# Two-layer attention and gated-scan mixer with memory attention and routed experts

A Trainium2 kernel in raw Bass, and a series of changes to it. Each change is traced through the code, then its result is given.

The kernel runs two layers over 256 tokens: layer 0 mixes with neighbourhood attention, layer 1 with a chunked gated scan, both attend to a memory, and both end in a mixture of 32 experts. Each engine has its own program, and semaphores alone order them. The sync engine streams weights into a ring of six 4096-column slots, plus two more in the arena; each transfer outside the further rounds counts 16 on its slot's `ring_in`, and refills wait for `ring_used`, which the tensor engine raises after its last read. The tensor engine writes the eight banks of `ps`, while the scalar and vector engines evacuate them, form the softmax, norm and routing values, and signal back. Experts run in groups of four over twelve fills, and further rounds run only when an expert receives more than 32 tokens.

## The inputs

The reference program's inputs, by name, type and shape:

~~~text
x: float32 [1, 256, 1024]
mem: float32 [1, 256, 1024]
mem_norm: float32 [1024]
final_norm: float32 [1024]
norm_mix: float32 [2, 1024]
norm_ffn: float32 [2, 1024]
w_mem_kv: float32 [2, 1024, 512]
w_out: float32 [2, 1024, 1024]
na_w_in: float32 [1, 1024, 2560]
na_rpb: float32 [1, 12, 15, 31]
gla_w_in: float32 [1, 1024, 2592]
gla_gate_up: float32 [1, 2, 16, 384]
gla_gate_bias: float32 [1, 2, 384]
gla_out_norm: float32 [1, 192]
moe_w_group: float32 [2, 1024, 4]
moe_b_group: float32 [2, 4]
moe_w_router: float32 [2, 1024, 32]
moe_b_router: float32 [2, 32]
moe_w1: float32 [2, 32, 1024, 512]
moe_w3: float32 [2, 32, 1024, 512]
moe_w2: float32 [2, 32, 512, 1024]
~~~

## The kernel

This version passes the check below. Parts that the changes do not touch are left out, as marked.

~~~python
from contextlib import ExitStack
import concourse.bass as bass
from concourse import mybir
F32 = mybir.dt.float32
I32 = mybir.dt.int32
ALU = mybir.AluOpType
ACT = mybir.ActivationFunctionType
AX_X = mybir.AxisListType.X
P = 128
D = 1024
T = 256
TT = T // P
KC = D // P
EPS = 1e-6
GRID = 64
DH = 64
MIX = 768
NPAIR = 6
MPAIR = 2
RPB_H, RPB_W = 15, 31
NA_DR = 6
HG, DK, DV, CH = 4, 96, 192, 64
NCH = T // CH
NG, EG = 4, 8
NE = NG * EG
FF = 512
E4 = 4
CAP = 32
NQ = NE // E4
SELS = 2 * NQ + 2
FILLS = 12
SLOT = 4096
RSLOTS = 6
SLOTS = 8
PAIRS = NQ // 2
LAPS = 2 * FILLS // SLOTS
BIG = 1e30
C_ID, C_ONE, C_TRI, C_IOTA, C_IOTAM, C_THR, C_NAM, C_MF, C_MB = 0, 128, 256, 384, 416, 448, 456, 520, 584
C_END = 648
NBANK = {0: (0, 2), 1: (4, 6), 2: (4, 6), 3: (0, 2), 4: (6, 0)}
KVB, WOB, OB, KSTB, RTB = (0, 2), ((0, 2), (4, 2)), (2, 0), (0, 1, 7, 6), (0, 4)
i_xs = {0: 0, 1: 1, 3: 2}
N1 = NPAIR + MPAIR
SMALL = 16 * 16
# ... lines 45 to 63 left out
def build(nc, x, mem, mem_norm, final_norm, norm_mix, norm_ffn, w_mem_kv, w_out, na_w_in, na_rpb, gla_w_in,
          gla_gate_up, gla_gate_bias, gla_out_norm, moe_w_group, moe_b_group, moe_w_router, moe_b_router,
          moe_w1, moe_w3, moe_w2, consts, out):
    with ExitStack() as ctx:
        def sb(name, shape, dt=F32):
            return ctx.enter_context(nc.sbuf_tensor(name, shape, dt))
        def sem(name):
            return ctx.enter_context(nc.semaphore(name))
# ... lines 72 to 90 left out
        ARENA = 15360
# ... lines 92 to 103 left out
        ps = ctx.enter_context(nc.psum_tensor("ps", [P, 8, 512], F32))
# ... lines 105 to 110 left out
        v0 = cut(4608, TT, MIX)
        qk = cut(6144, 2, 2, T)
        mqT0 = cut(7168, MPAIR, T)
        prob0 = cut(7680, 2, TT, T)
        pT0 = xs[:, 0, :].rearrange("p (h a k) -> p h a k", h=2, a=TT)
        memT = cut(ARENA - 2048, KC, T)
        v1 = cut(0, TT, MIX)
        g1 = cut(1536, TT, MIX)
        qT = cut(3072, HG, T, parts=DK)
        kT = cut(4096, HG, T, parts=DK)
        bcum = cut(5120, 2, HG * T, parts=DK)
        qi = cut(7168, 2, HG * T, parts=DK)
        ki = cut(9216, 2, HG * T, parts=DK)
        qs = cut(11264, 2, HG * T, parts=DK)
        ks = cut(13312, 2, HG * T, parts=DK)
        mqT1 = mixT[:, 6:8, :]
        prob1 = mixT[:, 0:4, :].rearrange("p (h a) k -> p h a k", h=2)
        pT1 = cut(3072, 2, TT, T)
        ksT = xs[:, :, :].rearrange("p a d -> p (a d)")[:, 0:2 * TT * HG * DK].rearrange(
            "p (d a h c) -> p d a h c", d=2, a=TT, h=HG)
        rT = xs[0:32, :, :].rearrange("p a d -> p (a d)")[:, 1792:2048]
        amask = cut(3072, 2, HG, TT, CH)
        asum = cut(4096, HG, TT, CH)
        state = cut(5120, 2, 3, HG, DV, parts=DK)
        sig1 = cut(13312, TT, MIX)
        ppos = cut(0, TT, NE + E4)
        wtok = cut(80, TT, NE + E4)
        sel = cut(160, TT, E4, CAP)
        selw = cut(416, TT, E4, CAP)
        selwT = cut(672, TT, P)
        xsel = cut(928, KC, P)
        sg = cut(1952, FF)
        act = cut(2464, FF)
        actT = cut(2976, FF // P, P)
        yb = cut(3488, D)
        lg = cut(4512, TT, NG + NE)
        t4a = cut(4600, TT, NG)
        goh = cut(4608, TT, NG)
        gpen = cut(4616, TT, NG)
        me = cut(4624, TT, NE)
        oh1 = cut(4688, TT, NE)
        oh2 = cut(4752, TT, NE)
        t32a = cut(4816, TT, NE)
        t32b = cut(4880, TT, NE)
        msk = cut(4944, TT, NE)
        sc = cut(5008, 16, TT)
        cmp8 = cut(5040, 8)
        ntmp = cut(5048, 2)
        mixT_as_tokens = mixT[:, :, :].rearrange("p c t -> p (c t)").rearrange("p (a d) -> p a d", a=TT)
        fin = hT[:, :, :].rearrange("p c t -> p (c t)").rearrange("p (a d) -> p a d", a=TT)
        fnorm = mixT[:, 0:4, :].rearrange("p c t -> p (c t)")
        arena_slots = cut(5120, SLOTS - RSLOTS, SLOT)
        sqj = hT[:, :, :].rearrange("p c t -> p (c t)")
        def norm_src(i):
            return mixT_as_tokens if i == 0 else xres
        s_x, s_mem, s_cst, s_rpb, s_small = sem("x_in"), sem("mem_in"), sem("const_in"), sem("rpb_in"), sem("small_in")
        s_gain = sem("gains_in")
        s_gup0 = sem("gup_zeroed")
        s_scrap = sem("scrap_written")
        s_fn = sem("final_norm_in")
        s_out = sem("out_written")
        ring_in = [sem(f"ring_in{i}") for i in range(SLOTS)]
        ring_used = sem("ring_used")
        dchain = sem("dve_chain")
        sp_spare = sem("sp_spare")
        fin_ready = sem("final_ready")
        next_round = sem("next_round")
        n_sq = sem("squares")
        n_var = sem("variance")
        n_sd = sem("deviation")
        n_xs = sem("scaled")
        n_tr = sem("transposed")
        n_hT = sem("normed")
        kv_mm = [sem(f"memkv_mm{i}") for i in range(2)]
        kv_cp = [sem(f"memkv_cp{i}") for i in range(2)]
        v_mm = [sem(f"v_mm{i}") for i in range(2)]
        v_cp = [sem(f"v_cp{i}") for i in range(2)]
        mq_cp = [sem(f"mq_cp{i}") for i in range(2)]
        qk_mm, qk_cp = sem("qk_mm"), sem("qk_cp")
        at_sc = sem("scores")
        at_mx = sem("negmax")
        at_ex = sem("exps")
        at_p = sem("probs")
        at_tr = sem("probsT_mm")
        at_pT = sem("probsT")
        at_o = sem("pv_mm")
        at_oT = sem("mixT")
        s_mask = sem("rpb_masked")
        res = [sem(f"mixed{i}") for i in range(2)]
        wo_mm = sem("wout_tile0")
        mq_mm = sem("mq_mm")
        r_mm, r_cp, z_mm, z_sb = sem("rank_mm"), sem("rank_cp"), sem("z_mm"), sem("z_biased")
        gq_mm, gq_cp = sem("gla_qk_mm"), sem("gla_qk_cp")
        g_mm, g_cp, g_ex = sem("g_mm"), sem("g_cp"), sem("g_sigmoid")
        l_na, l_ex, l_ln = sem("neg_abs"), sem("ls_exp"), sem("ls_ln")
        d_b, d_mid, d_last = sem("b_cum"), sem("b_minus_mid"), sem("last_minus_b")
        e_done = sem("decay_exps")
        q_in, k_in, q_st, k_st = sem("q_intra"), sem("k_intra"), sem("q_state"), sem("k_state")
        kst_mm, kst_cp = sem("k_stateT_mm"), sem("k_stateT")
        a_mm, a_cp = sem("a_mm"), sem("a_masked")
        u_mm, u_st = sem("u_mm"), sem("state_ready")
        o_mm, o_sq, o_var, o_sd, o_mix = sem("o_mm"), sem("o_squares"), sem("o_variance"), sem("o_dev"), sem("o_mix")
        m_tr, m_cp = sem("mix_tr"), sem("mix_cp")
        resets = sem("scan_resets")
        rt_mm = [sem(f"logits{i}") for i in range(2)]
        rt_d = [sem(f"exp_in{i}") for i in range(2)]
        rt_e = [sem(f"exp_out{i}") for i in range(2)]
        rt_m = [sem(f"routed{i}") for i in range(2)]
        rt_p = [sem(f"positions{i}") for i in range(2)]
        rt_n = [sem(f"rounds{i}") for i in range(2)]
        moe_done = [sem(f"moe_done{i}") for i in range(2)]
        class Quads:
            def __init__(self, tag):
                self.sel_ready = sem(f"sel_ready_{tag}")
                self.selT_mm = sem(f"selT_mm_{tag}")
                self.gathered = sem(f"gathered_{tag}")
                self.xsel_ready = sem(f"xsel_ready_{tag}")
                self.selwT_ready = sem(f"selwT_ready_{tag}")
                self.exp_done = sem(f"exp_done_{tag}")
                self.silu = sem(f"silu_{tag}")
                self.act_ready = sem(f"act_ready_{tag}")
                self.actT_mm = sem(f"actT_mm_{tag}")
                self.actT_ready = sem(f"actT_ready_{tag}")
                self.yb_ready = sem(f"yb_ready_{tag}")
                self.scattered = sem(f"scattered_{tag}")
                self.added = sem(f"added_{tag}")
        PRE0 = 10
        B1 = PRE0 + NQ * FILLS + 1
        PRE1 = B1 + 10
        def rows(w, c0, c1):
            return w.rearrange("(p k) n -> p k n", k=KC)[:, :, c0:c1]
        def slot_view(slot):
            return ring[:, slot * SLOT:(slot + 1) * SLOT] if slot < RSLOTS else arena_slots[:, slot - RSLOTS, :]
        def region(slot, off, n, k):
            a = ring[:, slot * SLOT + off:slot * SLOT + off + n * k]
            return a.rearrange("p (k n) -> p k n", k=k)
        win0, win1 = na_w_in[0], gla_w_in[0]
        KV_FILL = FILLS
        kvw = [region(0, 0, 512, KC),
               slot_view((PRE0 + KV_FILL) % SLOTS).rearrange("p (k n) -> p k n", k=KC)]
        vw0 = region(1, 0, MIX, KC)
        mqw0 = region(1, MIX * KC, 256, KC)
        qkw = [[region(3 + p // 2, (p % 2) * 2048 + t * 1024, P, KC) for t in range(2)] for p in range(NPAIR)]
        wow = [[region(s, 0, D, 4) for s in (0, 1)], [region(s, 0, D, 4) for s in (3, 4)]]
        rw1 = region(3, 0, 288, KC)
        qkw1 = [[region(4, (3 * t + j) * P * KC, P, KC) for j in range(3)] for t in range(2)]
        vgw1 = region(0, 0, 2 * MIX, KC)
        wo_src = [[w_out[l][512 * i:512 * i + 512, :].rearrange("(c p) n -> p c n", p=P) for i in range(2)]
                  for l in range(2)]
        stream0 = [(0, 0, kvw[0], rows(w_mem_kv[0], 0, 512)),
                   (1, 0, vw0, rows(win0, 2 * MIX, 3 * MIX)),
                   (2, 0, mqw0, rows(win0, 3 * MIX, 3 * MIX + 256))]
        for p in range(NPAIR):
            for t in range(2):
                stream0.append((3 + p // 2, 0, qkw[p][t], rows(win0, t * MIX + p * P, t * MIX + p * P + P)))
        stream0 += [(0, 1, wow[0][0], wo_src[0][0]), (1, 3, wow[0][1], wo_src[0][1])]
        stream1 = [(3, B1 - 7, rw1, rows(win1, 3 * MIX, 3 * MIX + 288)),
                   *[(5, B1 - 5, qkw1[t][j][:, :, c0:c0 + n], rows(win1, t * HG * DK + w0, t * HG * DK + w0 + n))
                     for t in range(2) for j in range(3) for c0, w0, n in ((0, j * DK, DK), (DK, 3 * DK + 32 * j, 32))],
                   (2, B1, vgw1, rows(win1, MIX, 3 * MIX)),
                   (3, B1 + 1, wow[1][0], wo_src[1][0]),
                   (4, B1 + 3, wow[1][1], wo_src[1][1])]
        count = [0] * SLOTS
        arrive0, arrive1 = [], []
        for slot, _, _, _ in stream0:
            count[slot] += 16
            arrive0.append((ring_in[slot], count[slot]))
        base0 = list(count)
        for n in range(NQ * FILLS + 1):
            count[(PRE0 + n) % SLOTS] += 16
        for slot, _, _, _ in stream1:
            count[slot] += 16
            arrive1.append((ring_in[slot], count[slot]))
        base1 = list(count)
        first, more = Quads("first"), Quads("more")
        class Run:
            def __init__(self, sig, slot0, ring_in, ring_used, in_base, used_base):
                self.sig, self.slot0, self.ring_in, self.ring_used = sig, slot0, ring_in, ring_used
                self.in_base, self.used_base = in_base, used_base
            def fill(self, pair, n):
                slot = (self.slot0 + n) % SLOTS
                return slot, pair * (LAPS * 16) + ((n // SLOTS + 1) * 16 + self.in_base[slot])
            def used(self, pair, n):
                return pair * (2 * FILLS) + (self.used_base + n)
        main = [Run(first, PRE0 % SLOTS, ring_in, ring_used, base0, PRE0),
                Run(first, 5, ring_in, ring_used, base1, PRE1)]
        more_in, more_used = [sem(f"more_in{i}") for i in range(SLOTS)], sem("more_used")
        extra = Run(more, 0, more_in, more_used, [0] * SLOTS, SLOTS)
        w1v = [moe_w1[l].rearrange("e (p k) f -> p e (k f)", k=KC) for l in range(2)]
        w3v = [moe_w3[l].rearrange("e (p k) f -> p e (k f)", k=KC) for l in range(2)]
        w2v = [moe_w2[l].rearrange("e (j p) n -> j p e n", p=P) for l in range(2)]
        def rounds(eng, l):
            hi = eng.value_load(nround[0:1, l:l + 1], min_val=0, max_val=(l + 1) * (T // CAP - 1))
            return (eng.value_load(nround[0:1, 0:1], min_val=0, max_val=T // CAP - 1) if l else 0), hi
        def small_loads():
            loads = [(gnorm[:], gla_out_norm[0:1, :].to_broadcast([P, DV])),
                     (gcol[:, 3, :], norm_mix[1].rearrange("(p k) -> p k", k=KC))]
            for l in range(2):
                loads += [(gcol[:, 2 + 2 * l, :], norm_ffn[l].rearrange("(p k) -> p k", k=KC)),
                          (wlog[:, l, :, 0:NG], moe_w_group[l].rearrange("(p k) n -> p k n", k=KC)),
                          (wlog[:, l, :, NG:NG + NE], moe_w_router[l].rearrange("(p k) n -> p k n", k=KC)),
                          (rbias[:, l, 0:NG], moe_b_group[l:l + 1, :].to_broadcast([P, NG])),
                          (rbias[:, l, NG:NG + NE], moe_b_router[l:l + 1, :].to_broadcast([P, NE]))]
            for d in range(2):
                loads += [(gup[16 * d:16 * d + 16, d, :], gla_gate_up[0, d])]
            assert SMALL == 16 * (len(loads) + 2)
            return loads
        block = ctx.enter_context(nc.Block())
        @block.sync
        def _(sp):
            sp.dma_start(mixT_as_tokens, mem[0].rearrange("(a p) d -> p a d", p=P)).then_inc(s_mem, 16)
            sp.dma_start(xres[:], x[0].rearrange("(a p) d -> p a d", p=P)).then_inc(s_x, 16)
            def fill(stream):
                for slot, need, dst, src in stream:
                    if need:
                        sp.wait_ge(ring_used, need)
                    sp.dma_start(dst, src).then_inc(ring_in[slot], 16)
            def quad_fills(rn, l, pair, g, n0):
                for f in range(FILLS):
                    slot, _ = rn.fill(pair, n0 + f)
                    sp.wait_ge(rn.ring_used, rn.used(pair, n0 + f - SLOTS + 1))
                    dst = slot_view(slot).rearrange("p (e n) -> p e n", e=E4)
                    if f < 8:
                        src = (w1v, w3v)[f // 4][l][:, bass.ds(g * E4, E4), (f % 4) * 1024:(f % 4) * 1024 + 1024]
                    else:
                        src = w2v[l][f - 8][:, bass.ds(g * E4, E4), :]
                    sp.dma_start(dst, src).then_inc(rn.ring_in[slot], 16)
            def experts(l):
                with sp.Fori(0, PAIRS - 1 if l == 0 else PAIRS) as pair:
                    for s in range(2):
                        quad_fills(main[l], l, pair, pair * 2 + s, s * FILLS)
                if l == 0:
                    last = PAIRS - 1
                    quad_fills(main[0], 0, last, NQ - 2, 0)
                    slot, _ = main[0].fill(last, KV_FILL)
                    sp.wait_ge(ring_used, main[0].used(last, KV_FILL - SLOTS + 1))
                    sp.dma_start(kvw[1], rows(w_mem_kv[1], 0, 512)).then_inc(ring_in[slot], 16)
                    quad_fills(main[0], 0, last, NQ - 1, FILLS + 1)
                sp.wait_ge(rt_n[l], 1)
                lo, hi = rounds(sp, l)
                with sp.If(hi > lo):
                    sp.wait_ge(ring_used, (B1, PRE1 + NQ * FILLS)[l])
                    with sp.Fori(lo, hi) as r:
                        with sp.Fori(0, PAIRS) as pair:
                            for s in range(2):
                                quad_fills(extra, l, r * PAIRS + pair, pair * 2 + s, s * FILLS)
                    sp.wait_ge(moe_done[l], 1)
                    sp.sem_inc(sp_spare, 1)
            sp.sem_inc(more_used, SLOTS)
            fill(stream0)
            experts(0)
            fill(stream1)
            experts(1)
            sp.wait_ge(s_out, 32)
        @block.gpsimd
        def _(pool):
            nc.gpsimd.memset(gup[:], 0.0).then_inc(s_gup0, 1)
            pool.wait_ge(s_gup0, 1)
            pool.wait_ge(ring_in[1], 16)
            for r in range(2):
                for i in range(NA_DR):
                    src = bass.AP(tensor=na_rpb.tensor, offset=na_rpb.offset + (i + 5 - r) * RPB_W + 15 - (GRID - 1),
                                  ap=[[1, GRID], [RPB_H * RPB_W, 2 * NPAIR], [1, GRID]])
                    pool.dma_start(rpbt[64 * r:64 * r + 64, :, i, :], src).then_inc(s_rpb, 16)
            pool.wait_ge(s_cst, 16)
            pool.wait_ge(s_rpb, 16 * 2 * NA_DR)
            rows_of = rpbt.rearrange("p h i c -> p (h i) c")
            nc.gpsimd.tensor_tensor(rows_of, rows_of, cst[:, C_NAM:C_NAM + GRID].unsqueeze(1).to_broadcast(
                [P, 2 * NPAIR * NA_DR, GRID]), ALU.add).then_inc(s_mask, 1)
            for dst, src in small_loads():
                pool.dma_start(dst, src).then_inc(s_small, 16)
            with nc.allow_non_contiguous_dma(reason="768 gate biases, feature on the partition"):
                for d in range(2):
                    pool.dma_start(gbias[:, d, :], gla_gate_bias[0, d].rearrange("(h p) -> p h", p=DK)).then_inc(s_small, 16)
            pool.wait_ge(moe_done[0], 1)
            kc = ks.rearrange("p d (n c) -> p d n c", c=CH)
            nc.gpsimd.memset(ks, 1.0).then_inc(resets, 1)
            pool.wait_ge(resets, 1)
            nc.gpsimd.memset(kc[:, 0, :, 0:1], 0.0).then_inc(resets, 1)
            nc.gpsimd.memset(kc[:, 1, :, CH - 1:CH], 0.0).then_inc(resets, 1)
        @block.tensor
        def _(pe):
            def arrived(a):
                pe.wait_ge(*a)
            def keep_warm(n, bank):
                for _ in range(n):
                    pe.matmul(ps[:, bank, :], ident, cst[:, 0:512], start=True, stop=True)
            def transpose_tile(i, src, a, bank):
                for k in range(KC):
                    t = pe.transpose(ps[:, bank + k // 4, (k % 4) * P:(k % 4) * P + P], src[:, a, k::KC], ident)
                t.then_inc(n_tr, 1)
            def transposes(i, src):
                for a in range(TT):
                    pe.wait_ge(n_xs, TT * i_xs[i] + a + 1)
                    transpose_tile(i, src, a, NBANK[i][a])
            def mem_kv(l):
                w = kvw[l]
                if l == 0:
                    arrived(arrive0[0])
                else:
                    slot, there = main[0].fill(PAIRS - 1, KV_FILL)
                    pe.wait_ge(ring_in[slot], there)
                for m in range(MPAIR):
                    for k in range(KC):
                        t = pe.matmul(ps[:, KVB[l], m * T:(m + 1) * T], w[:, k, m * P:(m + 1) * P], memT[:, k, :],
                                      start=k == 0, stop=k == KC - 1)
                t.then_inc(kv_mm[l], 1)
                for a in range(TT):
                    for k in range(KC):
                        t = pe.matmul(ps[:, KVB[l] + 1, a * 256:a * 256 + 256], memT[:, k, a * P:(a + 1) * P], w[:, k, 256:512],
                                      start=k == 0, stop=k == KC - 1)
                t.then_inc(ring_used, 1)
            def token_rows(w, n0, a, half, bank):
                for k in range(KC):
                    t = pe.matmul(ps[:, bank, 0:384], hT[:, k, a * P:(a + 1) * P],
                                  w[:, k, n0 + 384 * half:n0 + 384 * half + 384], start=k == 0, stop=k == KC - 1)
                return t
            def scores(l, p, q_of, k_of):
                for a in range(TT):
                    for h in range(2):
                        r = slice(64 * h, 64 * h + 64)
                        t = pe.matmul(ps[:, 2 + h, a * T:(a + 1) * T], q_of[r, a * P:(a + 1) * P], k_of[r, :],
                                      start=True, stop=True)
                t.then_inc(at_sc, 1)
            def probs_T(n, prob):
                pe.wait_ge(at_p, n + 1)
                for h in range(2):
                    for a in range(TT):
                        for kt in range(TT):
                            t = pe.transpose(ps[:, 4 + h, kt * T + a * P:kt * T + a * P + P],
                                             prob[:, h, a, kt * P:(kt + 1) * P], ident)
                t.then_inc(at_tr, 1)
            def weighted(n, pT, v_of):
                pe.wait_ge(at_pT, n + 1)
                for h in range(2):
                    for kt in range(TT):
                        t = pe.matmul(ps[64 * h:64 * h + 64, 6, 0:T], v_of(h, kt), pT[:, h, kt, :],
                                      start=kt == 0, stop=kt == TT - 1)
                t.then_inc(at_o, 1)
            def out_proj(l, a, chunks, last):
                for c in chunks:
                    for half in range(2):
                        t = pe.matmul(ps[:, WOB[l][a] + half, :], mixT[:, c, a * P:(a + 1) * P],
                                      wow[l][c // 4][:, c % 4, 512 * half:512 * half + 512],
                                      start=c == 6, stop=c == last)
                return t
            def logits(l, a):
                pe.wait_ge(s_small, SMALL)
                pe.wait_ge(n_hT, TT * (2 * l + 2) + a + 1)
                for k in range(KC):
                    t = pe.matmul(ps[:, RTB[l], a * 64:a * 64 + NG + NE], hT[:, k, a * P:(a + 1) * P], wlog[:, l, k, :],
                                  start=k == 0, stop=k == KC - 1)
                return t
            def route(l):
                rb = RTB[l]
                logits(l, 1).then_inc(rt_mm[l], 1)
                keep_warm(5, 7)
                pe.wait_ge(rt_m[l], 1)
                pe.matmul(ps[:, rb + 1, 0:NE], tri, msk[:, 0, :], start=True, stop=True)
                pe.matmul(ps[:, rb + 1, NE:2 * NE], ones, msk[:, 0, :], start=True, stop=False)
                pe.matmul(ps[:, rb + 1, NE:2 * NE], tri, msk[:, 1, :], start=False, stop=True).then_inc(rt_p[l], 1)
                pe.matmul(ps[:, rb + 2, 0:NE], ones, msk[:, 0, :], start=True, stop=False)
                pe.matmul(ps[:, rb + 2, 0:NE], ones, msk[:, 1, :], start=False, stop=True).then_inc(rt_p[l], 1)
            def quad(rn, c, pair, n0, sel_count, warm=0):
                pe.wait_ge(rn.sig.sel_ready, sel_count)
# ... lines 476 to 484 left out
                for f in range(8):
                    if f % 2 == 0 and f < 4:
                        pe.wait_ge(rn.sig.xsel_ready, c * 2 + f // 2 + 1)
                    slot, there = rn.fill(pair, n0 + f)
                    pe.wait_ge(rn.ring_in[slot], there)
                    for kk in range(2):
                        k = 2 * (f % 4) + kk
                        for e in range(E4):
                            o = e * 1024 + kk * FF
                            t = pe.matmul(ps[32 * e:32 * e + 32, 4 + f // 4, :], xsel[:, k, 32 * e:32 * e + 32],
                                          slot_view(slot)[:, o:o + FF], start=k == 0, stop=k == KC - 1, tile_position=(0, 32 * e))
                    t.then_inc(rn.ring_used, 1)
                pe.wait_ge(rn.sig.act_ready, c + 1)
                for j in range(4):
                    t = pe.transpose(ps[:, 3, j * P:(j + 1) * P], act[:, j * P:(j + 1) * P], ident)
                t.then_inc(rn.sig.actT_mm, 1)
                pe.wait_ge(rn.sig.actT_ready, c + 1)
                for j in range(4):
                    keep_warm(warm, 2)
                    f = 8 + j
                    slot, there = rn.fill(pair, n0 + f)
                    pe.wait_ge(rn.ring_in[slot], there)
                    for half in range(2):
                        for e in range(E4):
                            o = e * D + half * 512
                            t = pe.matmul(ps[32 * e:32 * e + 32, 6 + half, :], actT[:, j, 32 * e:32 * e + 32],
                                          slot_view(slot)[:, o:o + 512], start=j == 0, stop=j == 3, tile_position=(0, 32 * e))
                    t.then_inc(rn.ring_used, 1)
                pe.wait_ge(rn.sig.selwT_ready, c + 1)
                pe.wait_ge(rn.sig.yb_ready, c * 2 + 2)
                for a in range(TT):
                    for half in range(2):
                        t = pe.matmul(ps[:, 4 + 2 * a + half, :], selwT[:, a, :], yb[:, half * 512:half * 512 + 512],
                                      start=True, stop=True)
                    t.then_inc(rn.sig.scattered, 1)
            def experts(l):
                with pe.Fori(0, PAIRS - 1) as pair:
                    for s in range(2):
                        quad(main[l], pair * 2 + (l * NQ + s), pair, s * FILLS, pair * 4 + (l * SELS + 1 + 2 * s))
                last = PAIRS - 1
                quad(main[l], l * NQ + NQ - 2, last, 0, l * SELS + 2 * NQ - 3)
                if l == 0:
                    mem_kv(1)
                    pe.wait_ge(kv_cp[1], 2)
                quad(main[l], l * NQ + NQ - 1, last, FILLS + (l == 0), l * SELS + 2 * NQ - 1, 2)
                if l == 0:
                    keep_warm(6, 2)
                pe.wait_ge(rt_n[l], 1)
                lo, hi = rounds(pe, l)
                with pe.If(hi > lo):
                    with pe.Fori(lo, hi) as r:
                        with pe.Fori(0, PAIRS) as pair:
                            for s in range(2):
                                quad(extra, r * NQ + pair * 2 + s, r * PAIRS + pair, s * FILLS,
                                     r * SELS + pair * 4 + (2 * s + 1))
            def v_na(p):
                return lambda h, kt: v0[:, kt, p * P + 64 * h:p * P + 64 * h + 64]
            def v_mem(l, m):
                return lambda h, kt: vm[:, l, kt, m * P + 64 * h:m * P + 64 * h + 64]
            pe.wait_ge(s_cst, 16)
            transposes(0, mixT_as_tokens)
            transposes(1, xs)
            pe.wait_ge(n_hT, TT)
            mem_kv(0)
            pe.wait_ge(n_hT, TT * 2)
            arrived(arrive0[2])
            for m in range(MPAIR):
                for k in range(KC):
                    t = pe.matmul(ps[:, 2, m * T:(m + 1) * T], mqw0[:, k, m * P:(m + 1) * P], hT[:, k, :],
                                  start=k == 0, stop=k == KC - 1)
            t.then_inc(mq_mm, 1)
            pe.wait_ge(mq_cp[0], 1)
            pe.wait_ge(kv_cp[0], 2)
            scores(0, 0, mqT0[:, 0, :], kTm[:, 0, 0, :])
            arrived(arrive0[1])
            for m in range(MPAIR):
                if m == 1:
                    pe.wait_ge(v_cp[0], 1)
                token_rows(vw0, 0, m, 0, 0)
                t = token_rows(vw0, 0, m, 1, 1)
                t.then_inc((v_mm[0], ring_used)[m], m + 1)
                probs_T(m, prob0)
                if m == 0:
                    scores(0, 1, mqT0[:, 1, :], kTm[:, 0, 1, :])
                else:
                    pe.wait_ge(at_oT, 1)
                weighted(m, pT0, v_mem(0, m))
            pe.wait_ge(v_cp[0], TT)
            for p in range(NPAIR):
                n = MPAIR + p
                if p % 2 == 0:
                    arrived(arrive0[3 + 2 * p + 3])
                if p >= 2:
                    pe.wait_ge(qk_cp, 2 * (p - 1))
                for t_ in range(2):
                    for k in range(KC):
                        t = pe.matmul(ps[:, p % 2, t_ * T:(t_ + 1) * T], qkw[p][t_][:, k, :], hT[:, k, :],
                                      start=k == 0, stop=k == KC - 1)
                t.then_inc(qk_mm if p % 2 == 0 else ring_used, 1)
                if p >= 1:
                    probs_T(n - 1, prob0)
                pe.wait_ge(qk_cp, 2 * (p + 1))
                scores(0, n, qk[:, p % 2, 0, :], qk[:, p % 2, 1, :])
                if p >= 1:
                    pe.wait_ge(at_oT, n - 1)
                    weighted(n - 1, pT0, v_na(p - 1))
            arrived(arrive0[15])
            arrived(arrive0[16])
            pe.wait_ge(at_oT, N1 - 2)
            out_proj(0, 0, (6, 7, 0, 1, 2, 3), 5)
            probs_T(N1 - 1, prob0)
            pe.wait_ge(at_oT, N1 - 1)
            out_proj(0, 0, (4,), 5)
            weighted(N1 - 1, pT0, v_na(NPAIR - 1))
            out_proj(0, 1, (6,), 5)
            pe.wait_ge(at_oT, N1)
            out_proj(0, 0, (5,), 5).then_inc(ring_used, 2)
            out_proj(0, 1, (7, 0, 1, 2), 5)
# ... lines 603 to 660 left out
            def out_gate(i):
                if i >= 2:
                    pe.wait_ge(g_cp, i - 1)
                t = token_rows(vgw1, MIX, i // 2, i % 2, i % 2)
                t.then_inc(g_mm, 1)
# ... lines 666 to 723 left out
            def mix_columns(a):
                pe.wait_ge(o_mix, a + 1)
                for c in range(6):
                    t = pe.transpose(ps[:, (6, 0)[a] + c // 4, (c % 4) * P:(c % 4) * P + P], g1[:, a, c * P:(c + 1) * P],
                                     ident)
                t.then_inc(m_tr, 1)
# ... lines 730 to 751 left out
            def table(func):
                nc.scalar.activation(scrap[:, 1:2], scrap[:, 0:1], func).then_inc(s_scrap, 1)
            def norm(i):
                src = norm_src(i)
                for a in range(TT):
                    if i in (2, 4):
                        act_e.wait_ge(res[i // 2 - 1], a + 1)
                    nc.scalar.activation(xs[:, a, :], src[:, a, :], ACT.Square,
                                         accum_out=st[:, 2 * i + a:2 * i + a + 1]).then_inc(n_sq, 1)
                act_e.wait_ge(n_var, i + 1)
                nc.scalar.activation(st[:, 24 + 2 * i:26 + 2 * i], st[:, 12 + 2 * i:14 + 2 * i], ACT.Sqrt).then_inc(n_sd, 1)
            def copy_kv(l):
                act_e.wait_ge(kv_mm[l], 1)
                nc.scalar.copy(kTm[:, l].rearrange("p m t -> p (m t)"), ps[:, KVB[l], :]).then_inc(kv_cp[l], 1)
                act_e.wait_ge(ring_used, (1, main[0].used(PAIRS - 1, KV_FILL + 1))[l])
                nc.scalar.copy(vm[:, l].rearrange("p a n -> p (a n)"), ps[:, KVB[l] + 1, :]).then_inc(kv_cp[l], 1)
# ... lines 768 to 776 left out
            def copy_pT(l, n, pT):
                act_e.wait_ge(at_tr, n + 1)
                nc.scalar.copy(pT.rearrange("p h a k -> p (h a k)"),
                               ps[:, 4:6, :].rearrange("p b n -> p (b n)")).then_inc(at_pT, 1)
            def by_row(t):
                return t.rearrange("p (r c) -> p r c", c=GRID)
            def copy_o(l, n, c):
                act_e.wait_ge(at_o, n + 1)
                if c < NPAIR:
                    nc.scalar.copy(by_row(mixT[:, c, :]), by_row(ps[:, 6, 0:T])[:, :, ::-1]).then_inc(at_oT, 1)
                else:
                    nc.scalar.copy(mixT[:, c, :], ps[:, 6, 0:T]).then_inc(at_oT, 1)
            def route(l):
                act_e.wait_ge(rt_d[l], 1)
                nc.scalar.activation(t4a, t4a, ACT.Exp).then_inc(rt_e[l], 1)
                act_e.wait_ge(rt_d[l], 2)
                nc.scalar.activation(sc[:, 6, :], sc[:, 5, :], ACT.Exp).then_inc(rt_e[l], 1)
# ... lines 794 to 803 left out
            def experts(l):
                with act_e.Fori(0, PAIRS - 1 if l == 0 else PAIRS) as pair:
                    for s in range(2):
                        quad(main[l], pair * 2 + (l * NQ + s), pair, s * FILLS)
                if l == 0:
                    quad(main[0], NQ - 2, PAIRS - 1, 0)
                    copy_kv(1)
                    quad(main[0], NQ - 1, PAIRS - 1, FILLS + 1)
                act_e.wait_ge(rt_n[l], 1)
                lo, hi = rounds(act_e, l)
                with act_e.If(hi > lo):
                    with act_e.Fori(lo, hi) as r:
                        with act_e.Fori(0, PAIRS) as pair:
                            for s in range(2):
                                quad(extra, r * NQ + pair * 2 + s, r * PAIRS + pair, s * FILLS)
# ... lines 819 to 896 left out
            def copy_gate(i):
                act_e.wait_ge(g_mm, i + 1)
                nc.scalar.copy(g1[:, i // 2, (i % 2) * 384:(i % 2) * 384 + 384], ps[:, i % 2, 0:384]).then_inc(g_cp, 1)
# ... lines 900 to 944 left out
        def _(dve):
            V = nc.vector
            cnt = [0]
            def link(ins):
                cnt[0] += 1
                ins.then_inc(dchain, 1)
                dve.wait_ge(dchain, cnt[0])
            def norm_scale(i):
                dve.wait_ge(n_sq, TT * (i + 1))
                V.tensor_scalar(st[:, 12 + 2 * i:14 + 2 * i], st[:, 2 * i:2 * i + 2], 1.0 / D, EPS, ALU.mult, ALU.add).then_inc(n_var, 1)
                dve.wait_ge(n_sd, i + 1)
                link(V.reciprocal(st[:, 48 + 2 * i:50 + 2 * i], st[:, 24 + 2 * i:26 + 2 * i]))
                return st[:, 48 + 2 * i:50 + 2 * i]
            def columns(i, a, hdst):
                dve.wait_ge(n_tr, TT * i + a + 1)
                b = NBANK[i][a]
                V.tensor_tensor(hdst[:, :, a * P:(a + 1) * P],
                                ps[:, b:b + 2, :].rearrange("p b (k t) -> p (b k) t", t=P),
                                gcol[:, i, :].unsqueeze(2).to_broadcast([P, KC, P]), ALU.mult).then_inc(n_hT, 1)
            def scale_tokens(i, dst):
                r = norm_scale(i)
                for a in range(TT):
                    V.tensor_scalar(dst[:, a, :], norm_src(i)[:, a, :], r[:, a:a + 1], None, ALU.mult).then_inc(n_xs, 1)
# ... lines 968 to 981 left out
            def softmax_div(l, n, prob):
                dve.wait_ge(at_ex, 4 * (n + 1))
                link(V.reciprocal(st[:, 60:64], st[:, 44:48]))
                V.tensor_tensor(prob.rearrange("p h a k -> p (h a) k"), prob.rearrange("p h a k -> p (h a) k"),
                                st[:, 60:64].unsqueeze(2).to_broadcast([P, 4, T]), ALU.mult).then_inc(at_p, 1)
# ... lines 987 to 1050 left out
            def further_rounds(l):
                link(V.tensor_tensor(cmp8, ntmp[:, 0:1].to_broadcast([P, 8]), cst[:, C_THR:C_THR + 8], ALU.is_gt))
                link(V.tensor_reduce(ntmp[:, 1:2], cmp8, AX_X, ALU.add))
                if l == 0:
                    link(V.tensor_copy(roundf[:], ntmp[:, 1:2]))
                    V.tensor_copy(nround[:, 0:1], ntmp[:, 1:2]).then_inc(rt_n[l], 1)
                else:
                    V.tensor_tensor(nround[:, 1:2], roundf[:], ntmp[:, 1:2], ALU.add).then_inc(rt_n[l], 1)
            def select(rn, g):
                V.tensor_tensor(sel, iota.unsqueeze(1).unsqueeze(1).to_broadcast([P, TT, E4, CAP]),
                                ppos[:, :, bass.ds(g * E4, E4)].unsqueeze(3).to_broadcast([P, TT, E4, CAP]),
                                ALU.is_equal).then_inc(rn.sig.sel_ready, 1)
            def select_w(rn, g, count):
                dve.wait_ge(rn.sig.sel_ready, count)
                V.tensor_tensor(selw, sel, wtok[:, :, bass.ds(g * E4, E4)].unsqueeze(3).to_broadcast([P, TT, E4, CAP]),
                                ALU.mult).then_inc(rn.sig.sel_ready, 1)
# ... lines 1067 to 1085 left out
            def experts(l):
                select(main[l], 0)
                dve.wait_ge(rt_p[l], 2)
                link(V.tensor_reduce(ntmp[:, 0:1], ps[:, RTB[l] + 2, 0:NE], AX_X, ALU.max))
                gates(l)
                select_w(main[l], 0, l * SELS + 1)
                further_rounds(l)
                with dve.Fori(0, PAIRS - 1 if l == 0 else PAIRS) as pair:
                    for s in range(2):
                        quad(main[l], l, pair * 2 + (l * NQ + s), pair, s * FILLS, pair * 2 + s,
                             pair * 4 + (l * SELS + 2 + 2 * s))
                if l == 0:
                    quad(main[0], 0, NQ - 2, PAIRS - 1, 0, NQ - 2, 2 * NQ - 2)
                    quad(main[0], 0, NQ - 1, PAIRS - 1, FILLS + 1, NQ - 1, 2 * NQ)
                dve.wait_ge(rt_n[l], 1)
                lo, hi = rounds(dve, l)
                with dve.If(hi > lo):
                    with dve.Fori(lo, hi) as r:
                        V.tensor_scalar(ppos, ppos, -float(CAP), None, ALU.add).then_inc(next_round, 1)
                        dve.wait_ge(next_round, r + 1)
                        select(extra, 0)
                        select_w(extra, 0, r * SELS + 1)
                        with dve.Fori(0, PAIRS) as pair:
                            for s in range(2):
                                quad(extra, l, r * NQ + pair * 2 + s, r * PAIRS + pair, s * FILLS, pair * 2 + s,
                                     r * SELS + pair * 4 + (2 + 2 * s))
                V.tensor_copy(ntmp[:, 0:1], xres[:, 0, 0:1]).then_inc(moe_done[l], 1)
# ... lines 1113 to 1149 left out
            def chunked(t, d):
                return t[:, d].rearrange("p (n c) -> p n c", c=CH)
            MID, LAST = (CH // 2 - 1, CH // 2), (CH - 1, 0)
# ... lines 1153 to 1194 left out
            def gate(a):
                dve.wait_ge(g_ex, a + 1)
                link(V.tensor_tensor(g1[:, a, :], g1[:, a, :], sig1[:, a, :], ALU.mult))
                link(V.tensor_tensor(g1[:, a, :].rearrange("p (h v) -> p h v", v=DV),
                                     g1[:, a, :].rearrange("p (h v) -> p h v", v=DV),
                                     gnorm[:].unsqueeze(1).to_broadcast([P, HG, DV]), ALU.mult))
# ... lines 1201 to 1229 left out
def kernel(**inputs):
# ... lines 1231 to 1237 left out
    for name in NAMES:
        a = np.ascontiguousarray(data[name])
        arrays[f"in_{name}"] = a
        args.append(nc.dram_tensor(f"in_{name}", a.shape, mybir.dt.from_np(a.dtype), kind="ExternalInput").ap())
    o = nc.dram_tensor("out_0", (1, T, D), F32, kind="ExternalOutput").ap()
# ... lines 1243 to 1245 left out
NAMES = ["x", "mem", "mem_norm", "final_norm", "norm_mix", "norm_ffn", "w_mem_kv", "w_out", "na_w_in", "na_rpb",
# ... lines 1247 to 1249 left out
~~~

## The check

Each version is built for the chip and then run in the instruction-level simulator with its race detector on. The run must end, and the outputs must be finite and agree with the reference within bounds. A version can fail by a data race (a PSUM bank conflict among them), a semaphore race, a deadlock, NaN or inf, wrong values, a read of memory that it has not written, or a refusal by the build. The simulator fills memory that was never written with NaN and refuses most reads of bytes that still belong to an earlier tile.

## Change 1, to the kernel above

~~~diff
--- before.py
+++ after.py
@@ -165,6 +165,7 @@
             return mixT_as_tokens if i == 0 else xres
         s_x, s_mem, s_cst, s_rpb, s_small = sem("x_in"), sem("mem_in"), sem("const_in"), sem("rpb_in"), sem("small_in")
         s_gain = sem("gains_in")
+        s_memv = sem("memory_v_weights_in")
         s_gup0 = sem("gup_zeroed")
         s_scrap = sem("scrap_written")
         s_fn = sem("final_norm_in")
@@ -257,7 +258,7 @@
         vgw1 = region(0, 0, 2 * MIX, KC)
         wo_src = [[w_out[l][512 * i:512 * i + 512, :].rearrange("(c p) n -> p c n", p=P) for i in range(2)]
                   for l in range(2)]
-        stream0 = [(0, 0, kvw[0], rows(w_mem_kv[0], 0, 512)),
+        stream0 = [(0, 0, kvw[0][:, :, 0:256], rows(w_mem_kv[0], 0, 256)),
                    (1, 0, vw0, rows(win0, 2 * MIX, 3 * MIX)),
                    (2, 0, mqw0, rows(win0, 3 * MIX, 3 * MIX + 256))]
         for p in range(NPAIR):
@@ -357,7 +358,9 @@
                     sp.wait_ge(moe_done[l], 1)
                     sp.sem_inc(sp_spare, 1)
             sp.sem_inc(more_used, SLOTS)
-            fill(stream0)
+            fill(stream0[0:1])
+            sp.dma_start(kvw[0][:, :, 256:512], rows(w_mem_kv[0], 256, 512)).then_inc(s_memv, 16)
+            fill(stream0[1:])
             experts(0)
             fill(stream1)
             experts(1)
@@ -415,6 +418,8 @@
                         t = pe.matmul(ps[:, KVB[l], m * T:(m + 1) * T], w[:, k, m * P:(m + 1) * P], memT[:, k, :],
                                       start=k == 0, stop=k == KC - 1)
                 t.then_inc(kv_mm[l], 1)
+                if l == 0:
+                    pe.wait_ge(s_memv, 16)
                 for a in range(TT):
                     for k in range(KC):
                         t = pe.matmul(ps[:, KVB[l] + 1, a * 256:a * 256 + 256], memT[:, k, a * P:(a + 1) * P], w[:, k, 256:512],
~~~

The change loads `kvw[0]` by two transfers, columns 0:256 counted on `ring_in[0]` and columns 256:512 on a new semaphore `s_memv`, for which `mem_kv(0)` waits before its value matmuls. Two things are to be checked: whether each half of `kvw[0]` has landed before the matmuls that read it, and whether the refill of slot 0 with `wow[0][0]` follows the last read of both halves.

The key matmuls read `w[:, k, m * P:(m + 1) * P]` for `m` 0 and 1, columns 0:256, behind `arrive0[0]`, which is `ring_in[0]` at 16. The only other `stream0` entry on slot 0 is `wow[0][0]`, held until `ring_used` is 1, so that 16 comes from the first half alone. The value matmuls read `w[:, k, 256:512]` behind `pe.wait_ge(s_memv, 16)`, counted by one transfer. The Trainium skill, "DMA: Bandwidth & Descriptors", states that the full 16 means all data has landed. Each half is in place before its readers.

`kvw[0]` is `region(0, 0, 512, KC)`, 4096 columns, and `wow[0][0]` covers the same 4096. Its transfer waits for `ring_used` at 1, first raised by the last value matmul of `mem_kv(0)`. The Trainium skill, "TensorE: Matmul & The Clock Gate", states that matmuls complete in program order, so all earlier key and value reads are finished. That matmul had itself waited for both halves, so the refill also follows both writes. `stream0` keeps its entries, and `arrive0[15]` remains 32.

Verdict: it passes the check.

Result: the version passed the check.

## Change 2, on top of change 1

~~~diff
--- before.py
+++ after.py
@@ -547,6 +547,7 @@
             def v_mem(l, m):
                 return lambda h, kt: vm[:, l, kt, m * P + 64 * h:m * P + 64 * h + 64]
             pe.wait_ge(s_cst, 16)
+            keep_warm(2, 7)
             transposes(0, mixT_as_tokens)
             transposes(1, xs)
             pe.wait_ge(n_hT, TT)
~~~

The change adds a call `keep_warm(2, 7)` on the tensor engine after its wait for `s_cst` and before the first `transposes`. Two things are to be checked: whether `ident` and `cst[:, 0:512]` are fully written when these matmuls read them, and whether bank 7 of `ps` holds no live value and is touched by no other engine while they write it.

`keep_warm` multiplies `ident` by `cst[:, 0:512]`, and the call stands after `pe.wait_ge(s_cst, 16)`. Sixteen is the full count of one transfer. Printed readers behind that same threshold use both ends of the range: `ident` at `C_ID` = 0 in the transposes, and `cst[:, C_NAM:C_NAM + GRID]`, columns 456:520, on gpsimd. The operands have landed, and nothing here writes them.

Each matmul writes 512 fp32 columns, exactly bank 7, with `start=True`, so the second replaces the first and no sum is carried on. The call precedes every transpose in the tensor engine's program. `transposes(0, mixT_as_tokens)` uses banks 0 to 3. With `NBANK[1]` = `(4, 6)`, the second tile of `transposes(1, xs)` overwrites all of bank 7 by its last four transposes.

The vector engine reads banks 6 and 7 in `columns` behind `n_tr` at `TT * 1 + 1 + 1` = 4, raised by that tile's last transpose. The Trainium skill, "TensorE: Matmul & The Clock Gate", states that matmuls start and complete in program order, so both warming writes are finished by then. No live value is lost and no engine meets them in the bank.

Verdict: it passes the check.

Result: the version passed the check.

## Change 3, to the kernel above

~~~diff
--- before.py
+++ after.py
@@ -257,7 +257,7 @@
         vgw1 = region(0, 0, 2 * MIX, KC)
         wo_src = [[w_out[l][512 * i:512 * i + 512, :].rearrange("(c p) n -> p c n", p=P) for i in range(2)]
                   for l in range(2)]
-        stream0 = [(0, 0, kvw[0], rows(w_mem_kv[0], 0, 512)),
+        stream0 = [(0, 0, kvw[0][:, :, 0:256], rows(w_mem_kv[0], 0, 256)),
                    (1, 0, vw0, rows(win0, 2 * MIX, 3 * MIX)),
                    (2, 0, mqw0, rows(win0, 3 * MIX, 3 * MIX + 256))]
         for p in range(NPAIR):
~~~

The change narrows the first `stream0` entry, so that its transfer into `kvw[0]` covers columns 0:256 of `w_mem_kv[0]` instead of 0:512. Two things are to be checked: whether the count that `arrive0[0]` expects on `ring_in[0]` still matches the transfers issued, and whether every column of `kvw[0]` that `mem_kv(0)` reads has been written with its weights by then.

The loop over `stream0` adds 16 for the first entry without looking at its width, and `fill` still issues one transfer for it with `.then_inc(ring_in[slot], 16)`. `arrive0[0]` is `(ring_in[0], 16)` as before, so `arrived(arrive0[0])` in `mem_kv(0)` passes. The count matches, but it counts a transfer and not its columns.

`kvw[0]` is `region(0, 0, 512, KC)`, so weight row `k` lies at ring columns `512 * k` to `512 * k + 511`. The narrowed transfer writes only the first 256 of each row. The key matmuls read exactly those. The value matmuls read `w[:, k, 256:512]`, starting with ring columns 256:512 at `a` = 0, `k` = 0.

The rest of `stream0` does not fill this gap. Slots 1 to 5 begin at ring column 4096, and the other slot 0 entry, `wow[0][0]`, waits for `ring_used` at 1, which the last value matmul itself raises. The first value matmul therefore reads 256 columns per partition that were never loaded; on a chip they would be leftover bytes, and the memory values would be wrong.

Verdict: it reads memory that it has not written, or goes out of bounds.

Result: the version read memory that it had not written, or went out of bounds.

~~~text
RuntimeError: Attempt to read data for sbuf tensor ring (id: 6) accessed memory that's uninitialized
~~~
